# A change to a kernel

A Trainium2 kernel in raw Bass. Each change is traced through the code before it is run; then its result is given, and at the end why.

## The inputs

From the reference program:

~~~python
D_MODEL = 1024
BATCH = 1
SEQ = 1024
DEPTH = 1
CHUNK = 64
MAX_STREAM_CHUNKS = 64
POOL_WINDOWS = (2, 4, 8, 16)
POOL_GROUPS = len(POOL_WINDOWS)
D_POOL = D_MODEL // 2
POOL_GW = D_POOL // POOL_GROUPS
D_CONV = D_MODEL // 2
CONV_WIDTH = 31
N_HEADS = 8
QK_NOPE = 64
QK_ROPE = 32
V_HEAD = 64
Q_LORA = 384
KV_LORA = 256
ROPE_THETA = 10000.0
Q_BLOCK = 128
N_BRANCH = 3
OFF_CONV = D_POOL
OFF_Q = OFF_CONV + 2 * D_CONV
OFF_KV = OFF_Q + Q_LORA
OFF_KR = OFF_KV + KV_LORA
OFF_GATE = OFF_KR + QK_ROPE
D_IN = OFF_GATE + N_BRANCH * D_MODEL
IN_SPLITS = (OFF_CONV, OFF_Q, OFF_KV, OFF_KR, OFF_GATE)
N_EXPERTS = 16
N_GROUPS = 4
EXPERTS_PER_GROUP = N_EXPERTS // N_GROUPS
TOPK_GROUPS = 1
TOP_K = 2
D_EXPERT = 512
MOE_BLOCK = 128
D_PLE = 256
DEEPNORM_ALPHA = (2 * DEPTH) ** 0.25
DEEPNORM_BETA = (8 * DEPTH) ** -0.25
LN_EPS = 1e-5
RMS_EPS = 1e-6
CTX_LEN = 256
GRID_W = 64
ATTN_HEADS = 4
ATTN_HEAD_DIM = 64
ATTN_V_DIM = 2 * ATTN_HEAD_DIM
ATTN_V_W = ATTN_HEADS * ATTN_V_DIM
def setup_inputs(seed=0):
    out = dict(first_inputs(seed))
    for name, value in second_inputs(seed + 1).items():
        if name != "x":
            out[name + "_2"] = value
    return out
def setup_inputs(seed=0):
    import zlib
    import numpy as np
    out = dict(_drawn_inputs(seed))
    spreads = {}
    factors = {'conv_ln_b': 2.713,
     'q_norm_g': 3.519,
     'kv_norm_g': 3.328,
     'norm_post_ffn_2': 4.045,
     'lambda_q2_2': 5.23,
     'lambda_k2_2': 3.92,
     'subln_g_2': 2.773}
    for name, (base, spread) in spreads.items():
        noise = np.random.default_rng([zlib.crc32(name.encode()), seed]).standard_normal(out[name].shape)
        drawn = base * np.exp(spread * noise) if base else spread * noise
        out[name] = jnp.asarray(drawn.astype(out[name].dtype))
    for name, factor in factors.items():
        out[name] = (out[name] * factor).astype(out[name].dtype)
    return out
~~~

## The kernel

This version passes the check below. Parts that the changes do not touch are left out, as marked.

~~~python
from contextlib import ExitStack
import numpy as np
import concourse.bass as bass
from concourse import mybir
F32 = mybir.dt.float32
I32 = mybir.dt.int32
F32R = mybir.dt.float32r
ALU = mybir.AluOpType
ACT = mybir.ActivationFunctionType
AX = mybir.AxisListType.X
P = 128
S = 1024
D = 1024
NT = S // P
ND = D // P
HALF = 512
# ... lines 17 to 21 left out
TAPS = 31
PADZ = 32
PADU = 16
WINDOWS = (2, 4, 8, 16)
NE, NG, EPG = 16, 4, 4
# ... lines 27 to 29 left out
FE = 512
# ... lines 31 to 33 left out
FE2 = 1024
NDN = 4
# ... lines 36 to 39 left out
    at = 0
# ... lines 41 to 53 left out
ARENA = 52096
BASE = 2560
UPPER = BASE + 20672
class Chain:
    def __init__(self, eng, sem, start=0):
        self.eng, self.sem, self.start, self.n = eng, sem, start, 0
# ... lines 60 to 67 left out
class Core:
    def __init__(self, nc, ctx, ins, out):
        self.nc, self.ins, self.out = nc, ins, out
        self.regions = {}
        self.loaded = nc.alloc_semaphore("constants_loaded")
        self.passed = nc.alloc_semaphore("waits_passed")
        self.used = []
        self.arena = ctx.enter_context(nc.sbuf_tensor("arena", [P, UPPER], F32))
        self.ps = ctx.enter_context(nc.psum_tensor("banks", [P, 8, HALF], F32))
    def open_upper(self, ctx, name, dt=F32, first=UPPER, end=ARENA):
        self.regions[first] = end, ctx.enter_context(self.nc.sbuf_tensor(name, [P, end - first], dt))
    def place(self, at, *shape, parts=P, dt=None):
        n = int(np.prod(shape))
        first, end, tensor = 0, UPPER, self.arena
        for x in self.regions:
            if first < x <= at:
                first, (end, tensor) = x, self.regions[x]
        assert at + n <= end, (at, shape)
        v = tensor[0:parts, at - first:at - first + n]
        if dt is not None:
            v = v.bitcast(dt)
        if len(shape) == 2:
            v = v.rearrange("p (a b) -> p a b", a=shape[0])
        elif len(shape) == 3:
            v = v.rearrange("p (a b c) -> p a b c", a=shape[0], b=shape[1])
        return v
    def col(self, name, a=0, b=None):
        at, n = COLS[name]
        return self.arena[:, at + a:at + (n if b is None else b)]
    def semaphore(self, name):
        sem = self.nc.alloc_semaphore(name)
        self.used.append(sem)
        return sem
# ... lines 101 to 107 left out
        self.used = []
    def scratch(self, name, shape, dt=F32):
        return self.nc.dram_tensor(name, shape, dt).ap()
def rounded(ap):
    return ap.bitcast(F32R)
def plain(ap):
    return ap.bitcast(F32)
def three_passes(pe, out, lhs, rhs, first, last):
    (lh, ll), (rh, rl) = lhs, rhs
    pe.matmul(out, rounded(lh), rounded(rh), start=first, stop=False, skip_group_check=True)
    pe.matmul(out, rounded(lh), rounded(rl), start=False, stop=False, skip_group_check=True)
    return pe.matmul(out, rounded(ll), rounded(rh), start=False, stop=last, skip_group_check=True)
# ... lines 120 to 134 left out
def norm_and_modulation(core, x_at, xhat_dram, hT, at, mod_dram):
    nc, ps = core.nc, core.ps
    sem = lambda n: core.semaphore("n1_" + n)
    loaded = [sem(f"loaded{i}") for i in range(NT)]
# ... lines 139 to 148 left out
    NC, NB = 6 * D // HALF, 4
# ... lines 150 to 242 left out
        src = z[:, ch, bass.ds(k + (PADZ - TAPS + 1), S)]
# ... lines 244 to 248 left out
    nc, ps, hT, u, z, acc, lat = core.nc, core.ps, m["hT"], m["u"], m["z"], m["acc"], m["lat"]
    sem = lambda n: core.semaphore("in_" + n)
    loaded, high_made, low_made, taken = ([sem(f"{n}{i}") for i in range(2)] for n in (
        "w", "high", "low", "taken"))
    done, cleared, h_high, h_low, gated, taps = map(sem, (
        "done", "cleared", "h_high", "h_low", "gated", "taps"))
    w = [core.place(m["w_at"] + i * D, ND, P) for i in range(2)]
    sg = core.place(m["acc_at"], S)
    at = m["split"]
# ... lines 258 to 260 left out
    fl = lambda t: t.rearrange("p a b -> p (a b)")
# ... lines 262 to 294 left out
            def split(i, j):
                a.wait_ge(loaded[j], i * 16 + 16)
                if not isinstance(i, int) or i:
                    a.wait_ge(done, i * 2 + (j - 1))
                a.activation(rounded(fl(wh[j])), fl(w[j]), ACT.Copy).then_inc(high_made[j], 1)
# ... lines 300 to 331 left out
            def split(i, j):
                v.wait_ge(high_made[j], i + 1)
                v.tensor_tensor(rounded(fl(wl[j])), fl(w[j]), plain(fl(wh[j])),
                                ALU.subtract).then_inc(low_made[j], 1)
# ... lines 336 to 376 left out
    for out, turn in ((sin_arg, 0.0), (cos_arg, 0.25)):
        chain.step(v.tensor_scalar(out, ang, float(1 / two_pi), turn, ALU.mult, ALU.add))
        chain.step(v.tensor_scalar(out, out, magic, magic, ALU.add, ALU.subtract))
    for out, turn, tmp in ((sin_arg, 0.0, pos_i.bitcast(F32)), (cos_arg, 0.25, pos_i.bitcast(F32))):
# ... lines 381 to 386 left out
    nc, ps, lat, u, z, acc, vt = core.nc, core.ps, m["lat"], m["u"], m["z"], m["acc"], m["vt"]
    sem = lambda n: core.semaphore("hb_" + n)
# ... lines 389 to 394 left out
    at = m["w_at"]
    t1, t2 = core.place(at, PADU + S), core.place(at + PADU + S, PADU + S)
    at = m["free"]
# ... lines 398 to 551 left out
    nc, ps, acc = core.nc, core.ps, m["acc"]
    sem = lambda n: core.semaphore("cf_" + n)
# ... lines 554 to 594 left out
    nc, ps, vt, oT = core.nc, core.ps, m["vt"], m["oT"]
    sem = lambda n: core.semaphore("at_" + n)
# ... lines 597 to 600 left out
    at = m["free"]
# ... lines 602 to 640 left out
                def turn(n):
                    i = n % NT
                    pe.wait_ge(exped, it * N + n + 3)
                    pe.wait_ge(moved, it * N + n)
                    for t in range(i + 1):
                        ins = pe.transpose(ps[:, 4 + t // 4, (t % 4) * P:(t % 4 + 1) * P],
                                           e[n % 2][:, t * P:(t + 1) * P], core.col("ident"))
                    ins.then_inc(turned, 1)
# ... lines 649 to 731 left out
def merge(core, m):
    nc, ps, hT = core.nc, core.ps, m["hT"]
    branch = (m["poolT"], m["acc"], m["oT"])
    sem = lambda n: core.semaphore("mg_" + n)
    g_loaded, p_loaded, stored = ([sem(f"{n}{i}") for i in range(2)] for n in ("g", "p", "stored"))
    h_high, h_low, high_made, low_made, gates_made, gated, made, used, ready, steps = map(sem, (
        "h_high", "h_low", "high", "low", "gates_made", "gated", "made", "used", "ready", "steps"))
    GW, PW, NU = 24 * P, 12 * P + 4, 6
    at = m["split"]
    hh, hl = core.place(at, ND, S), core.place(at + ND * S, ND, S)
    wh, wl = core.place(at + 2 * ND * S, GW), core.place(at + 2 * ND * S + GW, GW)
    at = m["free"]
# ... lines 744 to 747 left out
    NSG = 4
    sg = [core.place(m["hT_at"] + 2 * GW + i * HALF, HALF) for i in range(NSG)]
    last = ND // 2 - 1
# ... lines 751 to 753 left out
            def load(it, j):
                t = it * 2 + j
                sp.wait_ge(low_made, t + 1)
                sp.dma_start(wg[j], core.ins["merge_w"][t][:, 0:GW]).then_inc(g_loaded[j], 16)
                sp.wait_ge(used, it * (2 * NU) + j * NU + 1)
                sp.dma_start(wp[j], core.ins["merge_w"][t][:, GW:GW + PW]).then_inc(p_loaded[j], 16)
# ... lines 760 to 802 left out
            def split(it, j):
                a.wait_ge(g_loaded[j], it * 16 + 16)
                a.activation(rounded(wh), wg[j], ACT.Copy).then_inc(high_made, 1)
            split(0, 0)
            def turn(it, j, nxt):
                n0 = it * (2 * NU) + j * NU
                a.wait_ge(p_loaded[j], it * 16 + 16)
                for n in range(NU):
                    b = n % 3
                    a.wait_ge(gates_made, n0 + n + 1)
                    a.wait_ge(used, n0 + n + 9)
                    a.activation(sg[(n + j * NU) % NSG], ps[:, n, :], ACT.Sigmoid,
                                 bias=wp[j][:, 12 * P + b:12 * P + b + 1]).then_inc(gated, 1)
                if nxt:
                    split(*nxt)
# ... lines 818 to 830 left out
            def split(it, j):
                v.wait_ge(high_made, it * 2 + j + 1)
                v.tensor_tensor(rounded(wl), wg[j], plain(wh), ALU.subtract).then_inc(low_made, 1)
# ... lines 834 to 867 left out
def flat2(ps, b):
    return ps[:, b:b + 2, :].rearrange("p a b -> p (a b)")
def output_and_gate(core, m):
    nc, ps = core.nc, core.ps
    sem = lambda n: core.semaphore("og_" + n)
# ... lines 873 to 882 left out
    at = m["low"]
# ... lines 884 to 886 left out
    at = UPPER
    ga, ba, g1, b1 = (core.place(at + i * D, D) for i in range(4))
    work = core.place(at + 4 * D, D)
    at = m["high"]
# ... lines 891 to 898 left out
    hT = tile(b["hT"])
# ... lines 900 to 915 left out
            def load(it, j):
                n = it * 2 + j
                sp.wait_ge(taken, it * 2 + j + 1)
                sp.dma_start(b[f"xh{j}"], m["xhat"][n]).then_inc(x_loaded[j], 16)
                sp.wait_ge(turned, it * 2 + j + 1)
                sp.dma_start(pin[j], core.ins["p_tiles"][n]).then_inc(p_loaded[j], 16)
# ... lines 922 to 1064 left out
    nc, ps = core.nc, core.ps
    sem = lambda n: core.semaphore("rt_" + n)
# ... lines 1067 to 1070 left out
    at = m["free"]
    def take(*shape):
        nonlocal at
        n = int(np.prod(shape))
        at += n
        return core.place(at - n, *shape)
# ... lines 1077 to 1086 left out
    fl = lambda t: t.rearrange("p a b -> p (a b)")
# ... lines 1088 to 1185 left out
def grouped_experts(core, m):
    nc, ps = core.nc, core.ps
    sem = lambda n: core.semaphore("e1_" + n)
    NU, NS, W = 4, 6, 2 * D
    loaded = [sem(f"slab{s}") for s in range(NS)]
    high_made = {True: sem("high_up"), False: sem("high_down")}
    low_made = {True: sem("low_up"), False: sem("low_down")}
    used = {True: sem("up_used"), False: sem("down_used")}
# ... lines 1194 to 1197 left out
    at = m["low"]
    def take(*shape, dt=None):
        nonlocal at
        n = int(np.prod(shape))
        at += n
        return core.place(at - n, *shape, dt=dt)
    raw = [take(W) for _ in range(NS)]
    x, yo = take(D), take(D)
    sg, h = take(FE), take(FE)
    idx = take(1, dt=I32)
    at = UPPER
    high, low = ([take(W) for _ in range(NS)] for _ in range(2))
    xT = take(ND, P), take(ND, P)
    hT = take(4, P), take(4, P)
    plan = m["plan"]
    fl = lambda t: t.rearrange("p a b -> p (a b)")
    slabs = {True: range(0, NU), False: range(NU, NS)}
    def count(up, j, s):
        return j * NU + s + 1 if up else j * (NS - NU) + (s - NU) + 1
    with nc.Block() as block:
        @block.sync
        def _(sp):
            def load(j, up):
                e = sp.value_load(plan[0:1, bass.ds(j, 1)], min_val=0, max_val=NE - 1)
                need = sp.value_load(plan[0:1, bass.ds(j + NBLK, 1)], min_val=0, max_val=1)
                src = core.ins["exp_up_k"] if up else core.ins["exp_down_k"]
                for s in slabs[up]:
                    c = (s - slabs[up][0]) * W
                    sp.wait_ge(low_made[up], count(up, j, s))
                    core.waited(sp)
                    sp.dma_start(raw[s], src[bass.ds(e, 1), :, c:c + W].rearrange("a p n -> (a p) n"),
                                 cond=need, bounds_check="skip_entire_dma").then_inc(loaded[s], 16)
# ... lines 1230 to 1261 left out
        def _(pe):
# ... lines 1263 to 1269 left out
            def products(j, up, act, bank):
                ks = 2 * len(slabs[up])
                for s in slabs[up]:
                    pe.wait_ge(low_made[up], count(up, j, s) + len(slabs[up]))
                    for k in range(2):
                        kk = 2 * (s - slabs[up][0]) + k
                        for c in range(2):
                            here = slice(k * D + c * HALF, k * D + (c + 1) * HALF)
# ... lines 1278 to 1280 left out
            def up(j):
                pe.wait_ge(x_low, j + 1)
                pe.wait_ge(h_ready, j)
                products(j, True, xT, 0)
            def turn_h(j):
                pe.wait_ge(h_ready, j + 1)
                pe.wait_ge(h_low, j)
                for k in range(4):
                    t = pe.transpose(ps[:, 4, k * P:(k + 1) * P], h[:, k * P:(k + 1) * P], core.col("ident"))
                t.then_inc(h_turned, 1)
            def down(j):
                pe.wait_ge(h_low, j + 1)
                pe.wait_ge(y_taken, j)
                products(j, False, hT, 5)
# ... lines 1295 to 1309 left out
        def _(a):
            def split(j, s):
                up = s < NU
                a.wait_ge(loaded[s], j * 16 + 16)
                a.wait_ge(used[up], count(up, j - 1, s) if not isinstance(j, int) or j else 0)
                a.activation(rounded(high[s]), raw[s], ACT.Copy).then_inc(high_made[up], 1)
            def move_x(j):
                a.wait_ge(x_turned, j + 1)
                a.wait_ge(used[True], j * NU)
                a.activation(rounded(fl(xT[0])), flat2(ps, 2), ACT.Copy).then_inc(x_high, 1)
            def silu(j):
                a.wait_ge(used[True], count(True, j, NU - 1))
                a.wait_ge(h_ready, j)
                a.activation(sg, ps[:, 0, :], ACT.Silu).then_inc(silu_done, 1)
# ... lines 1324 to 1348 left out
        def _(v):
            v.sem_inc(low_made[True], NU)
            v.sem_inc(low_made[False], NS - NU)
            def split(j, s):
                up = s < NU
                v.wait_ge(high_made[up], count(up, j, s))
                v.tensor_tensor(rounded(low[s]), raw[s], plain(high[s]), ALU.subtract).then_inc(low_made[up], 1)
            def move_x(j):
                v.wait_ge(x_high, j + 1)
                v.tensor_tensor(rounded(fl(xT[1])), flat2(ps, 2), plain(fl(xT[0])), ALU.subtract).then_inc(x_low, 1)
            def gate(j):
                v.wait_ge(silu_done, j + 1)
                v.wait_ge(h_turned, j)
                v.tensor_tensor(h, sg, ps[:, 1, :], ALU.mult).then_inc(h_ready, 1)
            def move_h(j):
                v.wait_ge(h_turned, j + 1)
                v.wait_ge(used[False], j * (NS - NU))
                v.tensor_copy(rounded(fl(hT[0])), ps[:, 4, :]).then_inc(h_high, 1)
                v.wait_ge(h_high, j + 1)
                v.tensor_tensor(rounded(fl(hT[1])), ps[:, 4, :], plain(fl(hT[0])), ALU.subtract).then_inc(h_low, 1)
# ... lines 1369 to 1386 left out
def prepare_columns(core, m):
    nc = core.nc
    sem = lambda n: core.semaphore("pc_" + n)
    loaded, steps, exped, lam = map(sem, ("loaded", "steps", "exped", "lam"))
# ... lines 1391 to 1423 left out
def context_input(core, m):
    nc, ps, xnT = core.nc, core.ps, m["xnT"]
    sem = lambda n: core.semaphore("cx_" + n)
    loaded, squared, rooted, scaled, turned, moved, pool_steps = map(sem, (
        "loaded", "squared", "rooted", "scaled", "turned", "moved", "pool_steps"))
    at = m["free"]
# ... lines 1430 to 1469 left out
def combine_experts(core, m):
    nc, ps, xnT = core.nc, core.ps, m["xnT"]
    sem = lambda n: core.semaphore("ce_" + n)
    r_loaded = [sem(f"r{i}") for i in range(2)]
    h_stored = [sem(f"h_stored{i}") for i in range(2)]
    gathered = [sem(f"y{i}") for i in range(2)]
# ... lines 1476 to 1479 left out
    at = m["free"]
    def take(*shape, dt=None):
        nonlocal at
        n = int(np.prod(shape))
        if at < UPPER < at + n:
            at = UPPER
        at += n
        return core.place(at - n, *shape, dt=dt)
# ... lines 1488 to 1493 left out
    last = NT // 2 - 1
# ... lines 1495 to 1620 left out
def second_projections(core, m):
    nc, ps, xnT = core.nc, core.ps, m["xnT"]
    sem = lambda n: core.semaphore("p2_" + n)
    loaded = [sem(f"w{i}") for i in range(2)]
    high_made = [sem(f"high{i}") for i in range(2)]
    low_made = [sem(f"low{i}") for i in range(2)]
    taken = [sem(f"taken{i}") for i in range(2)]
    done, x_high, x_low, copied = map(sem, ("done", "x_high", "x_low", "copied"))
    w = [core.place(m["free"] + i * D, ND, P) for i in range(2)]
    at = m["split"]
# ... lines 1631 to 1633 left out
    fl = lambda t: t.rearrange("p a b -> p (a b)")
# ... lines 1635 to 1639 left out
        for first, end, dst, widths in parts:
# ... lines 1641 to 1644 left out
    with nc.Block() as block:
# ... lines 1646 to 1654 left out
        def _(pe):
            pe.wait_ge(x_low, ND)
            def turn(i, dst, first, widths, more):
                nb = len(widths)
                for j in range(2):
                    pe.wait_ge(low_made[j], i + 1)
                    pe.wait_ge(taken[j], i + 1)
                    if dst is m["k"]:
                        pe.wait_ge(taken[1 - j], i + 1 if j == 0 else i + 2)
                    for c, width in enumerate(widths):
                        for k in range(ND):
                            here = slice(c * HALF, c * HALF + width)
                            t = three_passes(pe, ps[:, nb * j + c, 0:width], (wh[j][:, k, :], wl[j][:, k, :]),
                                             (xh[:, k, here], xl[:, k, here]), k == 0, k == ND - 1)
                    t.then_inc(done, 1)
            sections(pe, turn)
        @block.scalar
        def _(a):
            a.sem_inc(taken[0], 1)
            a.sem_inc(taken[1], 1)
            def split(i, j):
                a.wait_ge(loaded[j], i * 16 + 16)
                if not isinstance(i, int):
                    a.wait_ge(done, i * 2 + (j - 1))
                a.activation(rounded(fl(wh[j])), fl(w[j]), ACT.Copy).then_inc(high_made[j], 1)
# ... lines 1680 to 1684 left out
            def turn(i, dst, first, widths, more):
# ... lines 1686 to 1704 left out
        def _(v):
# ... lines 1706 to 1709 left out
            def split(i, j):
                v.wait_ge(high_made[j], i + 1)
                v.tensor_tensor(rounded(fl(wl[j])), fl(w[j]), plain(fl(wh[j])),
                                ALU.subtract).then_inc(low_made[j], 1)
            split(0, 0)
            split(0, 1)
            def turn(i, dst, first, widths, more):
                for j in range(2):
                    if dst is None and j == 1:
                        v.wait_ge(taken[0], i + 2)
                        v.wait_ge(done, i * 2 + 2)
                        for c in range(2):
                            u = m["u2"][:, bass.ds(i - first, 1), c * HALF:(c + 1) * HALF]
                            t = v.tensor_tensor(u, u, ps[:, 2 + c:3 + c, :], ALU.mult)
                        t.then_inc(taken[1], 1)
                    if more:
                        split(i + 1, j)
            sections(v, turn)
def rotate_and_convolve(core, m):
    nc, ps = core.nc, core.ps
    sem = lambda n: core.semaphore("rc_" + n)
    (tables, swapped, sined, cosined, added, v_turned, v_moved, copied, steps) = map(sem, (
        "tables", "swapped", "sined", "cosined", "added", "v_turned", "v_moved", "copied", "steps"))
# ... lines 1733 to 1735 left out
    raw = [q[:, h, :] for h in range(4)] + [k[:, h, 0:S] for h in range(4)]
    dst = [q2[:, h] for h in range(4)] + [k2[:, h] for h in range(4)]
    acc = m["conv2"]
    NU = 8
    with nc.Block() as block:
# ... lines 1741 to 1767 left out
        def _(v):
# ... lines 1769 to 1781 left out
            for h in range(4):
                src = u[:, h, :]
                c.did(v.tensor_scalar(acc[:, h, :], src, wc(h, 1), None, ALU.mult))
            c.wait()
            for h in range(4):
                src = u[:, h, :]
# ... lines 1788 to 1790 left out
            for h in range(4):
                src = u[:, h, :]
# ... lines 1793 to 1807 left out
def differential_attention(core, m):
    nc, ps, q2, k2, vt = core.nc, core.ps, m["q2"], m["k2"], m["v2"]
    sem = lambda n: core.semaphore("da_" + n)
    (staged, scored, biased, exped, combined, turned, moved, summed, kept, steps) = map(sem, (
        "staged", "scored", "biased", "exped", "combined", "turned", "moved", "summed", "kept", "steps"))
    at = m["free"]
    def take(*shape, parts=P):
        nonlocal at
        n = int(np.prod(shape))
        at += n
        return core.place(at - n, *shape, parts=parts)
    q = [take(2, P, parts=64) for _ in range(2)]
    e = [take(2, SA) for _ in range(2)]
    at = m["free_too"]
# ... lines 1822 to 1828 left out
    last = G // 2 - 1
# ... lines 1830 to 1832 left out
    with nc.Block() as block:
# ... lines 1834 to 1847 left out
        def _(pe):
# ... lines 1849 to 1863 left out
            def turn(it, j, r):
                g = it * 2 + j
                lo, hi = GROUPS[r]
                if r == 0:
                    pe.wait_ge(combined, g + 1)
                pe.wait_ge(moved, g * 3 + r + 1)
                if r == 1:
                    pe.wait_ge(kept, g + 2)
                for t in range(lo, hi):
                    ins = pe.transpose(ps[:, 6 + (j * 3 + r) % 2, (t - lo) * P:(t - lo + 1) * P],
                                       e[j][:, 1, t * P:(t + 1) * P], core.col("ident"))
                ins.then_inc(turned, 1)
            def sums(it, j):
# ... lines 1877 to 1879 left out
                for t in range(NK2):
                    ins = pe.matmul(ps[:, 6 + j, CTX:CTX + P], at_[j][:, t, :],
                                    vt[:, t, bass.ds(h * P, P)], start=(t == 0), stop=(t == NK2 - 1),
                                    skip_group_check=True)
# ... lines 1884 to 1905 left out
        def _(v):
# ... lines 1907 to 1915 left out
            def first(c, it, j):
# ... lines 1917 to 1939 left out
            before = c.n
# ... lines 1941 to 1956 left out
        def _(a):
# ... lines 1958 to 1966 left out
            def move(it, j, r):
# ... lines 1968 to 1971 left out
                a.activation(at_[j].rearrange("p a b -> p (a b)")[:, lo * P:hi * P],
                             ps[:, 6 + (j * 3 + r) % 2, 0:(hi - lo) * P], ACT.Copy).then_inc(moved, 1)
# ... lines 1974 to 1988 left out
def attention_output(core, m):
    nc, ps, o, oT = core.nc, core.ps, m["o2"], m["o2T"]
    sem = lambda n: core.semaphore("ao_" + n)
    squared, reduced, rooted, normed, turned, moved, pool_steps = map(sem, (
# ... lines 1993 to 1997 left out
    with nc.Block() as block:
# ... lines 1999 to 2008 left out
        def _(a):
            a.activation(sq, rows, ACT.Square).then_inc(squared, 1)
            for i in range(NT):
                a.wait_ge(turned, i + 1)
                a.activation(oT[:, :, i * P:(i + 1) * P],
                             ps[:, i % 2, :].rearrange("p (a b) -> p a b", b=P), ACT.Copy).then_inc(moved, 1)
# ... lines 2015 to 2047 left out
def mix_output(core, m):
    nc, ps = core.nc, core.ps
    sem = lambda n: core.semaphore("mo_" + n)
# ... lines 2051 to 2053 left out
    (zeroed, staged, made, squared, rooted, taken, h_ready, h_squared, h_rooted, x_ready,
     turned, moved, routed, kept, steps, pool_steps, ff_cleared) = map(sem, (
# ... lines 2056 to 2059 left out
    at = m["free"]
    def take(*shape):
        nonlocal at
        n = int(np.prod(shape))
        at += n
        return core.place(at - n, *shape)
# ... lines 2066 to 2068 left out
    xT, sq, t, zero = take(ND, P), take(D), take(D), take(D)
    ss, rs, hs, hr = (take(1) for _ in range(4))
    g1, sh2, sc2 = m["rows"][0:3]
    with nc.Block() as block:
        @block.sync
        def _(sp):
            with sp.Fori(0, NT // 2) as it:
                for j in range(2):
                    sp.wait_ge(h_ready, it * 2 + j + 1)
# ... lines 2078 to 2109 left out
        def _(pe):
            pe.sem_inc(made, 2)
# ... lines 2112 to 2144 left out
        def _(a):
            with a.Fori(0, NT // 2) as it:
                for j in range(2):
# ... lines 2148 to 2150 left out
                    a.activation(sq, flat2(ps, 2 * j), ACT.Square, accum_out=ss).then_inc(squared, 1)
                    a.wait_ge(h_ready, n + 3)
# ... lines 2153 to 2159 left out
                    a.activation(xT.rearrange("p a b -> p (a b)"), flat2(ps, 4), ACT.Copy).then_inc(moved, 1)
# ... lines 2161 to 2163 left out
        def _(v):
            v.sem_inc(taken, 2)
            v.sem_inc(h_ready, 2)
# ... lines 2167 to 2172 left out
            def step(it, j):
# ... lines 2174 to 2177 left out
                v.scalar_tensor_tensor(t, flat2(ps, 2 * j), rs, g1, ALU.mult, ALU.mult).then_inc(taken, 1)
# ... lines 2179 to 2181 left out
                v.tensor_tensor(h[j], t, hin[j], ALU.add).then_inc(h_ready, 1)
                v.wait_ge(h_rooted, n + 1)
                v.wait_ge(h_ready, n + 3)
# ... lines 2185 to 2188 left out
                v.wait_ge(routed, n + 1)
                v.tensor_copy(m["logits2"][:, bass.ds(it * (2 * NE) + j * NE, NE)], ps[:, 6, 0:NE])\
                 .then_inc(kept, 1)
# ... lines 2192 to 2204 stand in the diff
    centred, exped, ready, turned, steps, chosen, back = map(sem, (
        "centred", "exped", "ready", "turned", "steps", "chosen", "back"))
    at = m["free"]
# ... lines 2208 to 2212 left out
    idf = core.place(at + 4 * P + S, CAP, parts=NE)
    fl = aff.rearrange("p a b -> p (a b)")
    spread = peak.unsqueeze(2).to_broadcast([P, NT, NE])
# ... lines 2216 to 2225 stand in the diff
            lg = m["logits2"].rearrange("p (a b) -> p a b", b=NE)
            c.step(v.tensor_reduce(peak, lg, AX, ALU.max))
            v.tensor_tensor(aff, lg, spread, ALU.subtract).then_inc(centred, 1)
# ... lines 2229 to 2233 left out
            c.step(v.tensor_copy(affT, flat2(ps, 0)[0:NE]))
# ... lines 2235 to 2244 left out
        def _(a):
            a.wait_ge(centred, 1)
            a.activation(fl, fl, ACT.Exp).then_inc(exped, 1)
# ... lines 2248 to 2253 left out
            pe.wait_ge(chosen, 1)
            pe.transpose(ps[:, 2, 0:NE], val, core.col("ident")[0:NE, 0:NE])
            pe.transpose(ps[:, 3, 0:NE], idf, core.col("ident")[0:NE, 0:NE]).then_inc(back, 1)
# ... lines 2257 to 2292 stand in the diff
                g.wait_ge(x_turned, e)
                g.wait_ge(gathered, e * 16)
                g.tensor_copy(xi, token[:, bass.ds(e, 1)]).then_inc(x_staged, 1)
                g.wait_ge(x_staged, e + 1)
                core.waited(g)
                g.indirect_dma_start(x, None, m["xn_rows"], bass.IndirectOffsetOnAxis(ap=xi, axis=0))\
                 .then_inc(gathered, 16)
            def add(e):
                g.wait_ge(added, e * 16)
                g.tensor_copy(yi, token[:, bass.ds(e, 1)]).then_inc(y_staged, 1)
                g.wait_ge(y_staged, e + 1)
                g.wait_ge(y_ready, e + 1)
                core.waited(g)
                g.indirect_dma_start(m["ff_rows"], bass.IndirectOffsetOnAxis(ap=yi, axis=0), yo, None,
                                     compute_op=ALU.add).then_inc(added, 16)
# ... lines 2308 to 2311 left out
                add(e - 2)
            add(NE - 2)
            add(NE - 1)
# ... lines 2315 to 2406 stand in the diff
    NB = 4
    loaded = [sem(f"loaded{i}") for i in range(NB)]
    squared, rooted, ready, stored, pool_steps, scaled = map(sem, (
        "squared", "rooted", "ready", "stored", "pool_steps", "scaled"))
    at = m["free"]
# ... lines 2412 to 2417 left out
    with nc.Block() as block:
        @block.sync
        def _(sp):
            for i in range(NT):
                sp.dma_start(ff[i], m["ff"][i]).then_inc(loaded[i % NB], 16)
                sp.dma_start(h[i], m["h3"][i]).then_inc(loaded[i % NB], 16)
                if i % NB == NB - 1 and i < NT - 1:
                    for q in loaded:
# ... lines 2426 to 2431 left out
        def _(a):
            for i in range(NT):
                a.wait_ge(loaded[i % NB], 32 * (i // NB + 1))
# ... lines 2435 to 2444 left out
        def _(v):
            for i in range(NT):
                v.wait_ge(rooted, i + 1)
                v.wait_ge(loaded[i % NB], 32 * (i // NB + 1))
# ... lines 2449 to 2451 left out
def build(nc, ins, out):
    with ExitStack() as ctx:
        core = Core(nc, ctx, ins, out)
# ... lines 2455 to 2461 left out
        def at(x):
            return BASE + x
        def run(stage, *args):
            stage(core, *args)
# ... lines 2466 to 2493 left out
        kind = ExitStack()
# ... lines 2495 to 2507 left out
        core.regions = {}
# ... lines 2509 to 2513 left out
        core.regions = {}
        kind = ExitStack()
        core.open_upper(kind, "upper_output")
        m["low"], m["high"] = at(0), at(37056)
        run(output_and_gate, m)
        m["free"] = at(0)
        core.free_semaphores()
        run(route, m)
        kind.close()
        with ExitStack() as kind:
            core.open_upper(kind, "upper_split", F32R)
            run(grouped_experts, m)
        middle = at(24960)
        core.open_upper(ctx, "upper_middle", F32, UPPER, middle)
        m["free"] = at(0)
        run(prepare_columns, m)
        m["xnT"] = core.place(at(0), ND, SA)
        m["free"] = at(10240)
        run(context_input, m)
        run(combine_experts, m)
# ... lines 2534 to 2536 left out
        m["v"] = core.place(at(13312), 4, SA)
        m["gb"] = core.place(UPPER, 4, S)
        m["free"], m["split"] = at(18432), middle
# ... lines 2540 to 2546 stand in the diff
        m["v2"] = core.place(at(8192), NK2, HALF)
        m["conv2"] = core.place(at(0), 4, S)
        core.free_semaphores()
        run(rotate_and_convolve, m)
        m["free"], m["free_too"] = at(13312), at(43392)
        m["o2"] = core.place(at(4096), NT, HALF)
        run(differential_attention, m)
# ... lines 2554 to 2556 left out
        m["wr2"] = core.place(at(41088), ND, NE)
        m["wo2_loaded"], m["rows_loaded"] = map(core.semaphore, ("wo2_loaded", "rows_loaded"))
# ... lines 2559 to 2570 stand in the diff
    return np.asarray(a).reshape(n, P).T
def constants(f):
    part = np.arange(P)
# ... lines 2574 to 2576 left out
    c["before"][:] = part[:, None] < part[None, :]
    other = (part // 32) * 32 + (part % 32 + 16) % 32
    c["swap"][other, part] = 1
    c["turn"][other, part] = np.where(part % 32 < 16, -1, 1)
# ... lines 2581 to 2608 left out
def kernel(**inputs):
# ... lines 2610 to 2613 left out
    at = {"pool": 0, "a": 512, "gate": 1024, "cq": 1536, "ckv": 1920, "kr": 2176, "gates": 2208}
    first = []
# ... lines 2616 to 2635 left out
    slab = lambda w: w.reshape(NE, ND, P, FE2)
    arrays = {
        "packed": constants(f), "x": f["x"], "ctx": f["ctx_2"], "b_ada": f["b_ada_2"],
        "w_ada": f["w_ada_2"][0].reshape(ND, P, 12, HALF).transpose(2, 1, 0, 3),
        "w_in_tiles": tiles_of(np.concatenate(first, axis=1)),
        "positions": f["positions"].reshape(S),
        "w_uq_k": by_k(np.concatenate([uq[:, :, :NOPE].reshape(3 * P, -1), uq[:, :, NOPE:].reshape(3 * P, -1)],
                                      axis=1)),
        "w_ukv_k": by_k(np.concatenate([ukv[:, :, :NOPE].reshape(2 * P, -1),
                                        ukv[:, :, NOPE:].reshape(2 * P, -1)], axis=1)),
# ... lines 2646 to 2652 left out
        "p_tiles": f["p"].reshape(NT, P, 2 * P),
        "exp_up_k": f["exp_w_up"][0].reshape(NE, ND, P, 2 * FE).transpose(0, 2, 1, 3).reshape(NE, P, -1),
        "exp_down_k": f["exp_w_down"][0].reshape(NE, 4, P, D).transpose(0, 2, 1, 3).reshape(NE, P, -1),
        "w_in2_tiles": tiles_of(np.concatenate([part(0), part(3), *mixed, part(1), part(2)], axis=1)),
        "cos2": np.cos(ang), "sin2": np.sin(ang),
# ... lines 2658 to 2664 stand in the diff
        assert v.dtype == (np.int32 if k == "positions" else np.float32), (k, v.dtype)
    nc = bacc.Bacc("TRN2", target_bir_lowering=False, num_devices=1)
    ins = {k: nc.dram_tensor("in_" + k, v.shape, I32 if v.dtype == np.int32 else F32,
                             kind="ExternalInput").ap() for k, v in arrays.items()}
    out = nc.dram_tensor("out", (1, S, D), F32, kind="ExternalOutput").ap()
# ... lines 2670 to 2672 left out
~~~

## The check

Each version is built for the chip and then run in the instruction-level simulator with its race detector on. The run must end, and the outputs must be finite and agree with the reference within bounds. A version can fail by a data race, a semaphore race, a deadlock, NaN or inf, wrong values, a read of memory that it has not written, or a refusal by the build. The simulator fills memory that was never written with NaN and refuses most reads of bytes that still belong to an earlier tile.

## Change 1, to the kernel above

~~~diff
--- before.py
+++ after.py
@@ -2192,13 +2192,8 @@
             with v.Fori(0, NT // 2) as it:
                 step(it, 0)
                 step(it, 1)
-def expert_slabs(core, m):
-    sem = lambda n: core.semaphore("e2_" + n)
-    at, up = m["slabs"], m["slabs_upper"]
-    m["gu"] = [core.place(at + k * 2 * FE2, 2 * FE2) for k in range(ND)]
-    m["dn"] = [core.place(up + k * 2 * D, 2, D) for k in range(NDN)]
-    m["gu_loaded"] = [sem(f"gu{k}") for k in range(ND)]
-    m["dn_loaded"] = [sem(f"dn{k}") for k in range(NDN)]
+RING = 4
+SLABS = ND + NDN
 def expert_choice(core, m):
     nc, ps = core.nc, core.ps
     sem = lambda n: core.semaphore("ec_" + n)
@@ -2216,10 +2211,8 @@
     with nc.Block() as block:
         @block.sync
         def _(sp):
-            for k in range(ND):
-                sp.dma_start(m["gu"][k], core.ins["gate_up2"][k]).then_inc(m["gu_loaded"][k], 16)
-            for k in range(NDN):
-                sp.dma_start(m["dn"][k], core.ins["down2"][k]).then_inc(m["dn_loaded"][k], 16)
+            for k in range(RING):
+                sp.dma_start(m["ring"][k], core.ins["gate_up2"][k]).then_inc(m["ring_loaded"][k], 16)
         @block.vector
         def _(v):
             c = Chain(v, steps)
@@ -2257,36 +2250,48 @@
 def chosen_experts(core, m):
     nc, ps = core.nc, core.ps
     sem = lambda n: core.semaphore("e2_" + n)
-    gu, dn, gu_loaded, dn_loaded = (m[n] for n in ("gu", "dn", "gu_loaded", "dn_loaded"))
-    (gu_used, dn_used, x_staged, gathered, x_turned, x_moved, silu_done, h_ready, h_turned, h_moved,
-     y_ready, y_staged, added) = map(sem, (
-         "gu_used", "dn_used", "x_staged", "gathered", "x_turned", "x_moved", "silu_done",
-         "h_ready", "h_turned", "h_moved", "y_ready", "y_staged", "added"))
+    raw, loaded = m["ring"], m["ring_loaded"]
+    (high_made, low_made, used, x_staged, gathered, x_turned, x_high, x_low, silu_done, h_ready,
+     h_turned, h_high, h_low, y_ready, y_staged, added) = map(sem, (
+         "high", "low", "used", "x_staged", "gathered", "x_turned", "x_high", "x_low", "silu_done",
+         "h_ready", "h_turned", "h_high", "h_low", "y_ready", "y_staged", "added"))
     at = m["free"]
     def take(*shape, dt=None):
         nonlocal at
         n = int(np.prod(shape))
         at += n
         return core.place(at - n, *shape, dt=dt)
-    x, xT, sg, h, hT, yo = take(D), take(ND, P), take(FE2), take(FE2), take(FE2 // P, P), take(D)
+    x, sg, h, yo = take(D), take(FE2), take(FE2), take(D)
     xi, yi = take(1, dt=I32), take(1, dt=I32)
+    at = m["split"]
+    high, low = ([take(2 * D) for _ in range(RING)] for _ in range(2))
+    xT, hT = ((take(ND, P), take(ND, P)) for _ in range(2))
     token = m["ec_token"]
+    fl = lambda t: t.rearrange("p a b -> p (a b)")
+    last = NE - 1
+    def up_slab(e, k):
+        if isinstance(e, int) and e == 0:
+            return k, k // RING + 1
+        return e * SLABS + (k - NDN), e * (SLABS // RING) + k // RING
+    def down_slab(e, k):
+        return e * SLABS + (SLABS + NDN + k), e * (SLABS // RING) + (SLABS // RING + 2)
     with nc.Block() as block:
         @block.sync
         def _(sp):
-            def load_gu(e):
-                for k in range(ND):
-                    sp.wait_ge(gu_used, e * ND + k + 1)
-                    sp.dma_start(gu[k], core.ins["gate_up2"][e * ND + k]).then_inc(gu_loaded[k], 16)
-            def load_dn(e):
+            def load(src, n, k):
+                sp.wait_ge(low_made, n[0] - (RING - 1))
+                sp.dma_start(raw[k % RING], src).then_inc(loaded[k % RING], 16)
+            def up(e, first=0):
+                for k in range(first, ND):
+                    load(core.ins["gate_up2"][e * ND + k], up_slab(e, k), k)
+            def down(e):
                 for k in range(NDN):
-                    sp.wait_ge(dn_used, e * NDN + k + 1)
-                    sp.dma_start(dn[k], core.ins["down2"][e * NDN + k]).then_inc(dn_loaded[k], 16)
-            load_gu(1)
-            with sp.Fori(2, NE) as e:
-                load_gu(e)
-                load_dn(e - 1)
-            load_dn(NE - 1)
+                    load(core.ins["down2"][e * NDN + k], down_slab(e, k), k)
+            up(0, RING)
+            with sp.Fori(1, NE) as e:
+                up(e)
+                down(e - 1)
+            down(last)
         @block.gpsimd
         def _(g):
             def gather(e):
@@ -2315,92 +2320,144 @@
             g.wait_ge(added, 16 * NE)
         @block.tensor
         def _(pe):
-            pe.sem_inc(gu_used, ND)
-            pe.sem_inc(dn_used, NDN)
             def turn_x(e):
                 pe.wait_ge(gathered, e * 16 + 16)
                 if not isinstance(e, int):
-                    pe.wait_ge(h_moved, e - 1)
+                    pe.wait_ge(h_low, e - 1)
                 for k in range(ND):
                     t = pe.transpose(ps[:, 4 + k // 4, (k % 4) * P:(k % 4 + 1) * P],
                                      x[:, k * P:(k + 1) * P], core.col("ident"))
                 t.then_inc(x_turned, 1)
             def up(e):
-                pe.wait_ge(x_moved, e + 1)
+                pe.wait_ge(x_low, e + 1)
                 pe.wait_ge(h_ready, e)
                 for k in range(ND):
-                    pe.wait_ge(gu_loaded[k], e * 16 + 16)
+                    pe.wait_ge(low_made, up_slab(e, k)[0] + 1)
                     for c in range(4):
-                        t = pe.matmul(ps[:, c, :], xT[:, k, :], gu[k][:, c * HALF:(c + 1) * HALF],
-                                      start=(k == 0), stop=(k == ND - 1), skip_group_check=True)
-                    t.then_inc(gu_used, 1)
+                        here = slice(c * HALF, (c + 1) * HALF)
+                        t = three_passes(pe, ps[:, c, :], (xT[0][:, k, :], xT[1][:, k, :]),
+                                         (high[k % RING][:, here], low[k % RING][:, here]),
+                                         k == 0, k == ND - 1)
+                    t.then_inc(used, 1)
             def turn_h(e):
                 pe.wait_ge(h_ready, e + 1)
-                pe.wait_ge(x_moved, NE if isinstance(e, int) and e == NE - 1 else e + 2)
+                pe.wait_ge(x_low, NE if isinstance(e, int) and e == last else e + 2)
                 for k in range(FE2 // P):
                     t = pe.transpose(ps[:, 4 + k // 4, (k % 4) * P:(k % 4 + 1) * P],
                                      h[:, k * P:(k + 1) * P], core.col("ident"))
                 t.then_inc(h_turned, 1)
             def down(e):
-                pe.wait_ge(h_moved, e + 1)
+                pe.wait_ge(h_low, e + 1)
                 pe.wait_ge(y_ready, e)
-                for k in range(FE2 // P):
-                    pe.wait_ge(dn_loaded[k // 2], e * 16 + 16)
-                    for c in range(2):
-                        t = pe.matmul(ps[:, 6 + c, :], hT[:, k, :], dn[k // 2][:, k % 2, c * HALF:(c + 1) * HALF],
-                                      start=(k == 0), stop=(k == FE2 // P - 1), skip_group_check=True)
-                    if k % 2:
-                        t.then_inc(dn_used, 1)
+                for k in range(NDN):
+                    pe.wait_ge(low_made, down_slab(e, k)[0] + 1)
+                    for kk in (2 * k, 2 * k + 1):
+                        for c in range(2):
+                            at = (kk % 2) * D + c * HALF
+                            t = three_passes(pe, ps[:, 6 + c, :], (hT[0][:, kk, :], hT[1][:, kk, :]),
+                                             (high[k][:, at:at + HALF], low[k][:, at:at + HALF]),
+                                             kk == 0, kk == FE2 // P - 1)
+                    t.then_inc(used, 1)
             turn_x(0)
             up(0)
             turn_x(1)
             turn_h(0)
-            with pe.Fori(1, NE - 1) as e:
+            with pe.Fori(1, last) as e:
                 up(e)
                 turn_x(e + 1)
                 down(e - 1)
                 turn_h(e)
-            up(NE - 1)
-            down(NE - 2)
-            turn_h(NE - 1)
-            down(NE - 1)
+            up(last)
+            down(last - 1)
+            turn_h(last)
+            down(last)
         @block.scalar
         def _(a):
+            def split(n, k):
+                before, fillings = n
+                a.wait_ge(loaded[k % RING], fillings * 16)
+                if not isinstance(before, int) or before >= RING:
+                    a.wait_ge(used, before - (RING - 1))
+                a.activation(rounded(high[k % RING]), raw[k % RING], ACT.Copy).then_inc(high_made, 1)
+            def up(e):
+                for k in range(ND):
+                    split(up_slab(e, k), k)
+            def down(e):
+                for k in range(NDN):
+                    split(down_slab(e, k), k)
             def move_x(e):
                 a.wait_ge(x_turned, e + 1)
-                a.wait_ge(gu_used, e * ND + ND)
-                a.activation(xT.rearrange("p a b -> p (a b)"), flat2(ps, 4), ACT.Copy).then_inc(x_moved, 1)
+                a.activation(rounded(fl(xT[0])), flat2(ps, 4), ACT.Copy).then_inc(x_high, 1)
             def silu(e):
-                a.wait_ge(gu_used, e * ND + 2 * ND)
+                a.wait_ge(used, up_slab(e, ND - 1)[0] + 1)
                 a.wait_ge(h_ready, e)
                 a.activation(sg, flat2(ps, 0), ACT.Silu).then_inc(silu_done, 1)
             move_x(0)
+            up(0)
             silu(0)
-            with a.Fori(1, NE) as e:
-                move_x(e)
+            move_x(1)
+            with a.Fori(1, last) as e:
+                up(e)
+                down(e - 1)
                 silu(e)
+                move_x(e + 1)
+            up(last)
+            down(last - 1)
+            silu(last)
+            down(last)
         @block.vector
         def _(v):
+            def split(n, k):
+                v.wait_ge(high_made, n[0] + 1)
+                v.tensor_tensor(rounded(low[k % RING]), raw[k % RING], plain(high[k % RING]),
+                                ALU.subtract).then_inc(low_made, 1)
+            def up(e, ks):
+                for k in ks:
+                    split(up_slab(e, k), k)
+            def down(e):
+                for k in range(NDN):
+                    split(down_slab(e, k), k)
+            def move_x(e):
+                v.wait_ge(x_high, e + 1)
+                v.tensor_tensor(rounded(fl(xT[1])), flat2(ps, 4), plain(fl(xT[0])),
+                                ALU.subtract).then_inc(x_low, 1)
             def gate(e):
                 v.wait_ge(silu_done, e + 1)
                 v.wait_ge(h_turned, e)
                 v.tensor_tensor(h, sg, flat2(ps, 2), ALU.mult).then_inc(h_ready, 1)
             def move_h(e):
                 v.wait_ge(h_turned, e + 1)
-                v.wait_ge(dn_used, e * NDN + NDN)
-                v.tensor_copy(hT.rearrange("p a b -> p (a b)"), flat2(ps, 4)).then_inc(h_moved, 1)
+                v.tensor_copy(rounded(fl(hT[0])), flat2(ps, 4)).then_inc(h_high, 1)
+                v.wait_ge(h_high, e + 1)
+                v.tensor_tensor(rounded(fl(hT[1])), flat2(ps, 4), plain(fl(hT[0])),
+                                ALU.subtract).then_inc(h_low, 1)
             def weigh(e):
-                v.wait_ge(dn_used, e * NDN + 2 * NDN)
+                v.wait_ge(used, down_slab(e, NDN - 1)[0] + 1)
                 v.wait_ge(added, e * 16)
                 v.tensor_scalar(yo, flat2(ps, 6), m["ec_weight"][:, bass.ds(e, 1)], None,
                                 ALU.mult).then_inc(y_ready, 1)
+            def turn(e, weighed, nxt):
+                up(e, range(RING))
+                move_h(e - 1)
+                if weighed:
+                    weigh(e - 2)
+                up(e, range(RING, ND))
+                down(e - 1)
+                gate(e)
+                if nxt:
+                    move_x(e + 1)
+            move_x(0)
+            up(0, range(ND))
             gate(0)
-            move_h(0)
-            with v.Fori(1, NE) as e:
-                gate(e)
-                weigh(e - 1)
-                move_h(e)
-            weigh(NE - 1)
+            move_x(1)
+            turn(1, False, True)
+            with v.Fori(2, last) as e:
+                turn(e, True, True)
+            turn(last, True, False)
+            move_h(last)
+            weigh(last - 1)
+            down(last)
+            weigh(last)
 def last_residual(core, m):
     nc = core.nc
     sem = lambda n: core.semaphore("lr_" + n)
@@ -2540,7 +2597,8 @@
         with ExitStack() as kind:
             core.open_upper(kind, "upper_split_xn", F32R, middle)
             run(second_projections, m)
-        core.open_upper(ctx, "upper_second", F32, middle)
+        kind = ExitStack()
+        core.open_upper(kind, "upper_second", F32, middle)
         m["q2"] = core.place(middle, 4, 2, S, parts=64)
         m["k2"] = core.place(at(33152), 4, 2, SA, parts=64)
         m["tables"], m["tmp"] = at(43392), at(45440)
@@ -2559,12 +2617,16 @@
         m["free"] = middle
         run(attention_output, m)
         run(mix_output, m)
-        m["slabs"], m["slabs_upper"] = middle, middle + 16384
-        expert_slabs(core, m)
-        m["free"] = at(12288)
+        m["ring"] = [core.place(at(12288 + k * 2 * D), 2 * D) for k in range(RING)]
+        m["ring_loaded"] = [core.semaphore(f"e2_ring{k}") for k in range(RING)]
+        m["free"] = at(4352)
         run(expert_choice, m)
-        m["free"] = at(0)
-        run(chosen_experts, m)
+        kind.close()
+        m["free"], m["split"] = at(0), middle
+        with ExitStack() as kind:
+            core.open_upper(kind, "upper_split_experts", F32R, middle)
+            run(chosen_experts, m)
+        core.open_upper(ctx, "upper_last", F32, middle)
         m["free"] = middle
         run(last_residual, m)
 def columns(a, n):
@@ -2658,7 +2720,7 @@
         "w_out2_k": by_k(f["w_out_2"][0]), "w_router2_k": by_k(f["w_router_2"][0]),
         "gate_up2": np.concatenate([slab(f["w_gate_2"][0]), slab(f["w_up_2"][0])], axis=3)
                       .reshape(NE * ND, P, 2 * FE2),
-        "down2": f["w_down_2"][0].reshape(NE * 4, 2, P, D).transpose(0, 2, 1, 3),
+        "down2": f["w_down_2"][0].reshape(NE * 4, 2, P, D).transpose(0, 2, 1, 3).reshape(NE * 4, P, 2 * D),
     }
     arrays = {k: np.ascontiguousarray(v) for k, v in arrays.items()}
     for k, v in arrays.items():
~~~

### Trace

1. The hunks, in order.
- `expert_slabs` goes, with its `gu`/`dn` buffers and `gu_loaded`/`dn_loaded`. `RING = 4` and `SLABS = ND + NDN` = 12 arrive.
- `expert_choice` sync: four loads into `m["ring"][k]`, counted on `ring_loaded[k]`.
- `chosen_experts` setup: semaphores `high_made`, `low_made`, `used`, `x_high`, `x_low`, `h_high`, `h_low`; buffers `high`, `low`, and split pairs `xT`, `hT`; index functions `up_slab`, `down_slab`.
- Sync: `load`, `up`, `down` over one ring.
- Tensor: three-pass products into banks 0-3 and 6-7; transposes stay in banks 4-5.
- Scalar and vector: split loops, high and low moves, a new order of work.
- `build`: `kind` for the upper tensor, ring placed at `at(12288)`, F32R upper region `upper_split_experts`, then `upper_last`.
- `kernel`: `down2` reshaped to `(NE * 4, P, 2 * D)`.

2. Shapes and space. A slab of `gate_up2` is [128, 2048] and a `down2` slab is now [128, 2*1024], so both match `raw` of 2*D = 2048 columns. The ring takes at(12288) to at(20480), below UPPER = at(20672). `middle` = 27520, so the F32R region holds 52096 - 27520 = 24576 words; `high` and `low` take 8*2048 = 16384, and `xT`, `hT` take 4*1024 = 4096, for 20480. This fits. Low region: `x, sg, h, yo` take 4096 words plus two index words, ending at at(4098). Where `ec_token` and `ec_weight` sit is in lines left out.

3. First trips of the ring numbering. The int branch gives `up_slab(0, k)` = k, so 0..7, fillings 1 (k<4) and 2. `expert_choice` loads 0..3; `up(0, RING)` loads 4..7 after `low_made` >= n - 3, that is 1..4. Slab 4 overwrites slot 0, whose subtract raises `low_made` to 1, and that subtract itself followed `high_made`, hence the scalar read. The raw slot is safe to refill.

4. Middle trips. `up_slab(1, k)` = 12 + k - 4 = 8..15. `down_slab(0, k)` = 16 + k = 16..19. `up_slab(2, k)` = 20..27, `down_slab(1, k)` = 28..31. Sync issues up(1), down(0), up(2), down(1), which is the same sequence with no gap. Fillings: slab 8 in slot 0 is the third, and `e * 3 + k // 4` = 3; slab 16 is the fifth, and 0*3 + 3 + 2 = 5. These agree with 16 per DMA on each slot's own semaphore. Only one DMA per slot semaphore is in flight, because a refill waits for the subtract of the previous filling.

5. Are `high` and `low` overwritten while a product reads them? Scalar waits `used >= before - 3`; for slab 8 that is `used` >= 5, so slabs 0..4 are consumed. The slot's former slab was 4. Vector's `low` write waits `high_made >= n + 1`, so it inherits that order. The Trainium skill says matmuls complete in program order, so a `used` increment on the last matmul of a slab covers the earlier ones.

6. Does the steady order close on itself? For e = 2, vector does `up(2, 0..3)`, `move_h(1)`, `weigh(0)`, `up(2, 4..7)`, `down(1)`, `gate(2)`, `move_x(3)`. `move_h(1)` needs `turn_h(1)`, which needs `x_low` >= 3, given by `move_x(2)` in the former turn. `weigh(0)` needs `used` >= 20; slabs 16..19 were split in turn(1) and PE's `down(0)` precedes `turn_h(1)`. PE's `up(2)` follows `turn_h(1)`, then frees slots for slabs 24..27 and 28..31. `turn_x(3)` waits `h_low` >= 2, from `move_h(1)`. `down(1)` waits `y_ready` >= 1, from `weigh(0)`. Every wait looks back to work already reachable, so the middle runs.

7. PSUM banks 4-5 are shared by x and h transposes. `turn_x(e)` waits `h_low` >= e - 1 and `turn_h(e)` waits `x_low` >= e + 2 (16 at the last), so each user waits for the other's copies. Scalar's read and vector's read are ordered by `x_high`. For h, vector does both. Banks 0-3 are released by `h_ready` and banks 6-7 by `y_ready`. No unordered access is printed here.

8. The last trip. With `NE` = 16, `last` = 15. In sync, `sp.Fori(1, NE)` ends at e = 15: `up(15)` has `up_slab(15, k)` = 180 + k - 4 = 176..183, and `down(14)` has 168 + 16 + k = 184..187. Exactly 188 slabs have then been issued, and the next in sequence would be 188. What does `down(last)` compute? `return e * SLABS + (SLABS + NDN + k), ...` gives 15*12 + 16 + k = 196..199. The eight numbers 188..195 would belong to an `up(16)` that does not exist. Is there a special case? `up_slab` has one for e == 0; `down_slab` has none for `last`.

9. Follow that number through the engines. Sync: `sp.wait_ge(low_made, n[0] - (RING - 1))` with n[0] = 196 asks for `low_made` >= 193. The only increment of `low_made` is vector's subtract, once per slab; there is no `v.sem_inc` in this block. Before `down(last)` vector can have made 188. So sync never issues the first of the last four loads.

10. Can another engine lift it? Scalar's `down(last)` waits `loaded[0]` >= `fillings * 16` = (45 + 5)*16 = 800, while slot 0 has received 188/4 = 47 fillings, 752. Vector waits `high_made` >= 197 while scalar has given 188. PE waits `low_made` >= 197. All four are stopped, and even if the loads were issued the totals would end at 48 fillings per slot and 192 slabs, short of 800 and 197.

11. Is anything before it fatal? `turn(last, True, False)` uses `up_slab(15, k)` and `down(14)`, which are in sequence. `move_h(15)` needs `turn_h(15)` with `x_low` >= 16, met by `move_x(15)` in the loop's last turn e = 14. `weigh(14)` needs `used` >= 184 + 3 + 1 = 188, which PE's `down(14)` reaches. So expert 14 finishes and only expert 15's down projection is stuck.

12. Remaining places. The split operands are F32R written through `rounded` views, as in `three_passes` elsewhere; `hT` is written by vector and scalar-free. GpSimd's `add(NE - 1)` needs `y_ready` = 16, which comes from the blocked `weigh(last)`, so it waits too and adds no other path. `kind.close()` comes after `expert_choice` and frees only the upper region; the ring is in the arena and survives.

13. Weighing. The ring's numbering is right from slab 0 to 187 and its slot reuse is ordered. The tail call `down(last)` names slabs 196..199 instead of 188..191, and the waits built on those numbers cannot be met on any schedule. No earlier fault is printed. The forecast is a hang at the last expert's down slabs, with sync waiting for `low_made` >= 193 at 188.

Verdict before the run: it deadlocks (chance of passing: 3 in 100).

### Result

The version deadlocked.

~~~text
DeadlockException: Deadlock detected!
simulate(): machine quiescent with 44 timeline(s) still parked — deadlock:
  core 0 I-10128: parked on SemWait { wait: SyncWait { sync_type: semaphore, id: 166, ant_name: Some("e2_low"), wait_mode: sem_ge_imm, wait_value: Some(197), wait_reg: None }, receive_overhead_ns: 29 }
  core 0 I-10146
~~~

## Trying a fix

Steps 8 to 10 found this. The printed wait, `e2_low` at 197, is the tensor engine's `pe.wait_ge(low_made, down_slab(e, k)[0] + 1)` with slab 196; the second timeline's line is cut. The last four slabs must be numbered 188 to 191, each with 48 fillings.

~~~diff
--- before.py
+++ after.py
@@ -2275,4 +2275,6 @@
         return e * SLABS + (k - NDN), e * (SLABS // RING) + k // RING
     def down_slab(e, k):
+        if isinstance(e, int) and e == last:
+            return e * SLABS + ND + k, (e + 1) * (SLABS // RING)
         return e * SLABS + (SLABS + NDN + k), e * (SLABS // RING) + (SLABS // RING + 2)
     with nc.Block() as block:
~~~

All engines share `down_slab`, so loads wait for `low_made` 185 to 188, scalar for 768 on each slot, tensor for 189 to 192 and `weigh(last)` for `used` 192. Every count is reachable. `down(last - 1)` keeps 184 to 187, and no space is added. What remains is a fault the hang hid: values or races in expert 15's tail, the left-out GpSimd lines, the placement of `ec_token`, or `last_residual` in `upper_last`. These look sound, so a pass is likely. Chance of passing: 88 in 100.

The patched version passed the check.

The run confirms that the last four slabs now complete under the simulator; the patched version was not run on a chip. The patch cures the fault and gives up no overlap and no part of the change. The callers of `down(last)` and `weigh(last)` could be mended instead, at more places. "All engines share `down_slab`" is false: GpSimd's printed code never calls it.

## Why change 1 failed

The rule comes from the code: a wait above the total of its increments is never met. The Trainium skill's page on debugging hangs lists unsatisfiable semaphore waits among usual causes, so a chip would hang as well (not run). Before the change, each of an expert's twelve `gu` and `dn` slabs had its own buffer and load semaphore, reused by the next expert, and `dn_used` counted down slabs alone, so no slab's number depended on a following expert.

The trace in hindsight. Steps 8 and 9 decided it, and both hold: step 8 found where the tail's slab numbers leave the sequence, and step 9 set sync's wait against the supply of increments. Step 2 left the places of `ec_token` and `ec_weight` open because those lines are left out. The patched version passed the check with only the tail changed, which settles that doubt for the simulator, along with the slot reuse and bank order closed in steps 3 to 7.

To carry over. Where a wait's count comes from an index function, as in a ring that interleaves two streams, compute that function at the last trip as well as the first, and compare its numbers and semaphore targets with the total number of increments that exist.
